# A change to a kernel

A Trainium2 kernel in raw Bass. Each change is traced through the code before it is run; then its result is given, and at the end why.

## The inputs

From the reference program:

~~~python
D_MODEL = 1024
BATCH = 1
SEQ = 1024
DEPTH = 1
ATTN_HEADS = 8
KV_HEADS = 2
HEAD_DIM = 64
ATTN_WIDTH = ATTN_HEADS * HEAD_DIM
KV_WIDTH = KV_HEADS * HEAD_DIM
CONV_CHANNELS = D_MODEL - ATTN_WIDTH
MIX_WIDTH = ATTN_WIDTH + CONV_CHANNELS
IN_WIDTH = ATTN_WIDTH + 2 * KV_WIDTH + 2 * CONV_CHANNELS
CONV_KERNEL = 31
WINDOW = 128
BLOCK = 128
ROPE_THETA = 10000.0
PEER_HEADS = 8
N_KEYS = 128
N_EXPERTS = N_KEYS * N_KEYS
PEER_QDIM = 256
PEER_TOPK = 16
PEER_BLOCK = 128
EPS = 1e-6
NEG = -1e30
kernel_name = "hymba_conformer_swa_peer_block"
_drawn_inputs = setup_inputs
def setup_inputs(seed: int = 0) -> dict:
    key = jax.random.key(seed)
    ks = jax.random.split(key, 20)
    f32 = jnp.float32
    L = DEPTH
    def gain(k, n):
        return (1.0 + 0.02 * jax.random.normal(k, (L, n), f32))
    return {
        "x": jax.random.normal(ks[0], (BATCH, SEQ, D_MODEL), f32),
        "norm_mix_g": gain(ks[1], D_MODEL),
        "w_in": jax.random.normal(ks[2], (L, D_MODEL, IN_WIDTH), f32) * D_MODEL ** -0.5,
        "conv_w": jax.random.normal(ks[3], (L, CONV_KERNEL, CONV_CHANNELS), f32) * CONV_KERNEL ** -0.5,
        "conv_b": 0.02 * jax.random.normal(ks[4], (L, CONV_CHANNELS), f32),
        "conv_ln_g": gain(ks[5], CONV_CHANNELS),
        "conv_ln_b": 0.02 * jax.random.normal(ks[6], (L, CONV_CHANNELS), f32),
        "attn_sinks": 0.5 * jax.random.normal(ks[7], (L, ATTN_HEADS), f32),
        "attn_out_g": gain(ks[8], ATTN_WIDTH),
        "conv_out_g": gain(ks[9], CONV_CHANNELS),
        "w_out": jax.random.normal(ks[10], (L, MIX_WIDTH, D_MODEL), f32) * (0.5 * MIX_WIDTH ** -0.5),
        "norm_ffn_g": gain(ks[11], D_MODEL),
        "peer_w_q": jax.random.normal(ks[12], (L, D_MODEL, PEER_HEADS * PEER_QDIM), f32) * D_MODEL ** -0.5,
        "peer_sub_keys": jax.random.normal(ks[13], (L, PEER_HEADS, 2, N_KEYS, PEER_QDIM // 2), f32) * (PEER_QDIM // 2) ** -0.5,
        "peer_u": jax.random.normal(ks[14], (L, N_EXPERTS, D_MODEL), f32) * D_MODEL ** -0.5,
        "peer_v": jax.random.normal(ks[15], (L, N_EXPERTS, D_MODEL), f32) * 0.5,
        "final_norm_g": (1.0 + 0.02 * jax.random.normal(ks[16], (D_MODEL,), f32)),
    }
def setup_inputs(seed=0):
    import zlib
    import numpy as np
    out = dict(_drawn_inputs(seed))
    spreads = {}
    factors = {'conv_ln_b': 2.792,
     'attn_sinks': 8.0,
     'attn_out_g': 2.986,
     'conv_out_g': 2.864,
     'final_norm_g': 2.86}
    for name, (base, spread) in spreads.items():
        noise = np.random.default_rng([zlib.crc32(name.encode()), seed]).standard_normal(out[name].shape)
        drawn = base * np.exp(spread * noise) if base else spread * noise
        out[name] = __import__('jax').numpy.asarray(drawn.astype(out[name].dtype))
    for name, factor in factors.items():
        out[name] = (out[name] * factor).astype(out[name].dtype)
    return out
~~~

## The kernel

This version passes the check below. Parts that the changes do not touch are left out, as marked.

~~~python
from contextlib import ExitStack
import concourse.bass as bass
from concourse import mybir
P = 128
D = 1024
T = 1024
DK = D // P
NT = T // P
HEADS, KVH, HD = 8, 2, 64
GQ = HEADS // KVH
CONV = 512
CC = CONV // P
# ... lines 13 to 15 left out
NKEY = 128
# ... lines 17 to 20 left out
HALF = T // 2
HT = HALF // P
SUB = 32
HOT = 8
HQ = HOT // 4
BLOCKS = P // HOT
# ... lines 27 to 47 stand in the diff
CH_GATE = (0, 2, 10, 12)
# ... lines 49 to 57 left out
G_EPS = CW + CC * TAPS
G_PI = G_EPS + 1
G_END = G_PI + 1
# ... lines 61 to 63 left out
BF16 = mybir.dt.bfloat16
# ... lines 65 to 74 stand in the diff
    early = ExitStack()
    def sb(name, shape, dt=F32, where=ctx):
        return where.enter_context(nc.sbuf_tensor(name, shape, dt))
    def at(offset, name, shape, dt=F32):
        with ExitStack() as there:
            if offset:
                there.enter_context(nc.sbuf_tensor(f"below_{name}", [P, offset // 4], F32))
            return there.enter_context(nc.sbuf_tensor(name, shape, dt))
    def sem(name):
        return ctx.enter_context(nc.semaphore(name))
    with ctx:
        con = sb("con", [P, C_COS])
        par = sb("par", [P, G_END])
        small = sb("small", [P, 64])
        iota2 = sb("iota2", [P, NKEY, 2], BF16)
        acc = sb("acc", [P, NT, D], where=early)
# ... lines 91 to 110 left out
        HN, MID = 32768, 65536
# ... lines 112 to 117 left out
        xh = [at(MID + 40960, "xh0", [P, DK, HALF], F32R), at(MID + 90592, "xh1", [P, DK, HALF], F32R)]
        xl = [at(MID + 57344, "xl0", [P, DK, HALF], F32R), at(MID + 106976, "xl1", [P, DK, HALF], F32R)]
        i16p = at(MID + 74208, "i16p", [P, NT, HP, TOPK, 2], BF16)
# ... lines 121 to 127 stand in the diff
        hsel = at(MID + 2048, "hsel", [P, HT, P])
        selI = at(MID + 4096, "selI", [P, HT, BLOCKS, 2, HOT], BF16)
# ... lines 130 to 139 left out
        idsE = at(MID + 38912, "idsE", [P, HT, P], U32)
# ... lines 141 to 163 stand in the diff
            st = s16[:, i, :, :].rearrange("p (h s) k -> p h s k", s=2)
# ... lines 165 to 168 left out
        def flat(t):
            return t[:, :, :].rearrange("p n k -> p (n k)")
        def bank2(b):
            return ps[:, b:b + 2, :].rearrange("p b n -> p (b n)")
# ... lines 173 to 178 left out
        def sems(names):
            return [sem(n) for n in names.split()]
# ... lines 181 to 187 left out
        ao_root, ao_rec, ao_scaled, ao_t, ao_mixed, at_ready, at_added = sems(
            "ao_root ao_rec ao_scaled ao_t ao_mixed at_ready at_added")
        wo_ready, h_ready, h_root, h_rec, h_scaled, h_t, hnT_ready = sems(
            "wo_ready h_ready h_root h_rec h_scaled h_t hnT_ready")
# ... lines 192 to 202 stand in the diff
        hot_eq, hot_plain, hot_scaled, gp_ready, gp_free = sems("hot_eq hot_plain hot_scaled gp_ready gp_free")
        gates_out = [sem("gates_out0"), sem("gates_out1")]
        xh_ready, xl_ready = sem("xh_ready"), sem("xl_ready")
        u_in = [sem(f"u_in{k}") for k in range(2)]
# ... lines 207 to 209 left out
        hp_ready, gelu_ready, w_ready, wh_ready, wl_ready = sems("hp_ready gelu_ready w_ready wh_ready wl_ready")
        op_ready, op_free = sems("op_ready op_free")
        f_root, f_ready, fg_in = sems("f_root f_ready fg_in")
# ... lines 213 to 220 left out
        def _(sp):
# ... lines 222 to 235 left out
            sp.dma_start(acc[:, HT:NT, :], x[HALF:T, :].rearrange("(n p) d -> p n d", p=P)).then_inc(x_in[1], 16)
            def load_wq(m):
# ... lines 238 to 254 stand in the diff
                             gbuf[m % 2][:, :, :].rearrange("p (g c) t -> p g (c t)", c=GC)).then_inc(gates_out[m % 2], 16)
# ... lines 256 to 260 left out
            load_x(0)
            load_x(1)
            for m in range(3, HP):
# ... lines 264 to 285 stand in the diff
                for c in range(GC):
                    n = g * GC + c
                    if not first or c >= 2:
# ... lines 289 to 291 left out
                    if not first or c >= VR:
                        sp.wait_ge(vh_ready, n - VR + 1)
                        sp.wait_ge(vl_ready, n - VR + 1)
                    sp.dma_start(v_raw[:, c % VR, :], v_tab[g * GC + c]).then_inc(v_in[c], 16)
                    if c == (0 if first else 1):
# ... lines 297 to 309 stand in the diff
            sp.wait_ge(f_out, 16 * NT)
        @block.gpsimd
        def _(pool):
# ... lines 313 to 316 left out
            for c in (0, 2):
# ... lines 318 to 323 left out
                for k in range(1, TAPS):
# ... lines 325 to 327 left out
                    nc.gpsimd.tensor_tensor(y, y, tap[:, k % 2, :], ALU.add)
                pool.drain()
                pool.sem_inc(conv_pool, 1)
            for m in range(HP):
# ... lines 332 to 357 stand in the diff
                n, k = divmod(q, P)
# ... lines 359 to 379 stand in the diff
                act.wait_ge(xT_in[k], 16)
# ... lines 381 to 404 left out
            def copy_part(j):
                act.wait_ge(part_ready, j + 1)
                t0 = j % 2 * HALF
# ... lines 408 to 496 left out
            def copy_query(m, half):
                act.wait_ge(q_ready, 2 * m + half + 1)
                if m >= 2:
                    act.wait_ge(ks_ready, 2 * (m - 2) + half + 1)
                nc.scalar.copy(qc[:, m % 2, half * HALF:(half + 1) * HALF], ps[:, 2 * (m % 2) + half, :]).then_inc(q_copied, 1)
            for m in range(HP):
                for half in range(2):
# ... lines 504 to 530 stand in the diff
                i, b = divmod(n, BLOCKS)
                m = n * HOT // SUB
                if b * HOT % SUB == 0 and m >= 2:
                    act.wait_ge(gates_out[m % 2], m // 2 * 16)
                for e in range(HQ):
# ... lines 536 to 592 stand in the diff
                    act.wait_ge(v_in[c], 16 * (g + 1))
                    nc.scalar.copy(vh[:, c, :], v_raw[:, c % VR, :]).then_inc(vh_ready, 1)
                    act.wait_ge(hp_ready, n + 1)
                    if not first or c >= 2:
                        act.wait_ge(wl_ready, n - 1)
# ... lines 598 to 605 stand in the diff
                        split_u(g + 1, c - 2)
            def final_squares(n):
                nc.scalar.activation(fjunk[:, :], acc[:, n, :], ACT.Square, accum_out=small[:, n:n + 1])
                act.drain()
            def final_root(n0, n1):
                nc.scalar.activation(small[:, 8 + n0:8 + n1], small[:, n0:n1], ACT.Sqrt, bias=par[:, G_EPS:G_PI],
                                     scale=1.0 / D).then_inc(f_root, 1)
            group(0, first=True)
# ... lines 614 to 627 stand in the diff
                final_root(HT + t, HT + t + 1)
        @block.vector
        def _(dve):
# ... lines 631 to 789 left out
            def pick(p, step):
# ... lines 791 to 849 left out
                elif step == 10:
                    dve.wait_ge(exp_ready, p + 1)
                    nc.vector.tensor_reduce(den[:, 1, :], best[:, :, :], AX.X, ALU.add)
                    dve.drain()
# ... lines 854 to 861 stand in the diff
                elif step in (12, 13):
                    rows = picks[:, :, :, :, :, :].rearrange("p d h c a e -> p (d h c) (a e)")
                    for n in (TOPK, TOPK // 2) if step == 12 else (TOPK // 4, TOPK // 8):
# ... lines 865 to 867 left out
                    if step == 13:
                        last.then_inc(sel_ready, 1)
                        if i < HT:
                            dve.drain()
                            nc.vector.scalar_tensor_tensor(out=idf[:, :], in0=sel3[:, 0, :], scalar=float(NKEY),
                                                           in1=sel3[:, 1, :], op0=ALU.mult, op1=ALU.add)
                            dve.drain()
                            nc.vector.tensor_copy(idsA[:, i, :], idf[:, :])
                            nc.vector.tensor_scalar(idsE[:, i, :], idf[:, :], par[:, G_PI:G_PI + 1], float(i * P * PITCH),
                                                    ALU.add, ALU.add).then_inc(ids_ready, 1)
            def low_wide(hb):
                dve.wait_ge(hx_ready, hb + 1)
                nc.vector.tensor_tensor(lx[hb % 2][:, :, :], xraw[:, hb % 2, :, :], hx[hb % 2][:, :, :].bitcast(F32),
                                        ALU.subtract).then_inc(lx_ready, 1)
            def mark(i, b):
                n = i * BLOCKS + b
                if b == 0:
                    dve.wait_ge(selT_ready, i + 1)
# ... lines 886 to 909 stand in the diff
                dve.wait_ge(uh_ready, n + 1)
# ... lines 911 to 937 stand in the diff
                    nc.vector.tensor_tensor(vl[:, c, :], v_raw[:, c % VR, :], vh[:, c, :].bitcast(F32),
                                            ALU.subtract).then_inc(vl_ready, 1)
                    if c == 0:
                        dve.wait_ge(g_in, 16 * (g + 1))
                    dve.wait_ge(gelu_ready, m + 1)
# ... lines 943 to 976 stand in the diff
                dve.drain()
# ... lines 978 to 992 stand in the diff
# ... lines 993 to 1150 left out
            def key_scores(m):
                for half in range(2):
# ... lines 1153 to 1155 left out
                    for n in range(HT):
                        t0 = half * HALF + n * P
# ... lines 1158 to 1173 left out
            for m in range(HP):
                query(m)
                if m:
# ... lines 1177 to 1183 stand in the diff
                    pe.wait_ge(ks_free, HP)
                for d in range(3):
                    last = nc.tensor.transpose(ps[:, 4, d * P:(d + 1) * P], sel3[:, d, :], ident)
                last.then_inc(selT_ps, 1)
            def hot_block(n):
                b = n % BLOCKS
                pe.wait_ge(hot_plain, n + 1 + RAW)
                pe.wait_ge(hot_scaled, n + 1 + RAW)
# ... lines 1192 to 1225 stand in the diff
                    pe.wait_ge(ul_ready, n + 1)
                    pe.wait_ge(uh_ready, n + 1)
                    if not first or c >= 2:
# ... lines 1229 to 1246 left out
                pe.wait_ge(wl_ready, g * GC + GC)
                for k in range(2):
                    second(k, [GC - 1]).then_inc(op_ready, 1)
                for k in range(2, 8):
# ... lines 1251 to 1258 stand in the diff
_INS = ["x", "norm_mix_g", "w_in", "conv_w", "conv_b", "conv_ln_g", "conv_ln_b", "attn_sinks", "attn_out_g",
        "conv_out_g", "w_out", "norm_ffn_g", "peer_w_q", "peer_sub_keys", "peer_u", "peer_v", "final_norm_g"]
def constants():
# ... lines 1262 to 1266 left out
    half = HD // 2
    for m in range(P):
        first = m % HD < half
# ... lines 1270 to 1279 left out
def kernel(**inputs):
# ... lines 1281 to 1284 left out
    def rows(m):
        return m.reshape(m.shape[0] // P, P, -1).transpose(1, 0, 2)
# ... lines 1287 to 1297 left out
    uX = a["peer_u"][0].reshape(NB, WIDTH, DK, P).transpose(0, 3, 2, 1)
# ... lines 1299 to 1317 left out
~~~

## The check

Each version is built for the chip and then run in the instruction-level simulator with its race detector on. The run must end, and the outputs must be finite and agree with the reference within bounds. A version can fail by a data race, a semaphore race, a deadlock, NaN or inf, wrong values, a read of memory that it has not written, or a refusal by the build. The simulator fills memory that was never written with NaN and refuses most reads of bytes that still belong to an earlier tile. The race detector takes semaphore waits and drains, with what follows from them, as order. Queue order serves between TensorE's matmuls and transposes, except in the row-tile case below; on another engine it does not order a compute instruction's write after an earlier compute instruction's read, whatever the distance. It also counts as data races, when nothing orders them, two engines on one PSUM bank and 32-partition quadrant, reads included; two matmuls from different row tiles of one tiling mode into one bank and quadrant; and two Pool instructions in which different Q7 cores both read or both write the same 16 partitions, the cores being counted from each operand's start partition. A wait on an engine's compute instruction covers its earlier compute instructions. Most reads of SBUF or PSUM bytes last written under another tensor's name are refused, padding included.

## Change 1, to the kernel above

~~~diff
--- before.py
+++ after.py
@@ -27,21 +27,24 @@
 RAW = 4
 ROWS = 2
 ROWS_CREDIT = ROWS * HQ
-BANKS = 4
+BANKS = 2
 WIDE = 4
 NCAND = WIDE * TOPK + (TOPK - WIDE) * WIDE
 STEPS_PICK = 14
-PICK_STEPS = 4
-PICKED = list(range(NT // 2, NT)) + list(range(NT // 2))
-TURN_AT = [STEPS_PICK * (i + 1) // (2 * PICK_STEPS) for i in range(NT // 2)]
+PT = 2
+PICKED = [4, 0, 5, 6, 7, 1, 2, 3]
+TURNED = [p for p in range(NT) if PICKED[p] >= HT]
 GC = 4
 NG = NKEY // GC
 NB = NKEY // 4
 WIDTH = 4 * P
 KH = DK // 2
 PITCH = NKEY * P
-HOT_FROM = NB
-HOTS = 2
+HALVES = 2 * NB
+HOT_SPAN = 3
+EARLY_ROWS = 96
+EARLY_CHUNKS = 8
+ROWS_FROM = 12
 VS = 8
 VR = 2
 PER_GROUP = P // (NG // HT)
@@ -65,10 +68,17 @@
 ALU = mybir.AluOpType
 ACT = mybir.ActivationFunctionType
 AX = mybir.AxisListType
+def picks_done(hb):
+    return min(NT * STEPS_PICK, NT * STEPS_PICK * (hb + 1) // HALVES)
+def half_of_step(k):
+    return next(hb for hb in range(HALVES) if picks_done(hb) > k)
+def share(total, parts, n):
+    return total * n // parts
 def decoder_block(nc, x, xT, w_in, w_out, w_q, keysT, uT, uX, v_tab, consts, params, final_g, out):
     gates = nc.dram_tensor("gates", (NG, P, HALF // SUB, GC, SUB), F32, kind="Internal").ap()
     hidden = nc.dram_tensor("hidden", (HALF, PITCH), F32, kind="Internal").ap()
     hidden_items = hidden.rearrange("t (e o) -> (t e) o", o=1)
+    x_rows = nc.dram_tensor("x_rows", (2, P, DK, HALF), F32, kind="Internal").ap()
     h_rows = nc.dram_tensor("h_rows", (P, NT, D), F32, kind="Internal").ap()
     v_rows = v_tab.rearrange("a b d -> (a b) d")
     ctx = ExitStack()
@@ -121,7 +131,7 @@
         wqbuf = at(MID + 123360, "wqbuf", [P, 2, DK, P])
         wqh = at(MID + 131552, "wqh", [P, 2, DK, P], F32R)
         xraw = at(HN, "xraw", [P, 2, KH, WIDTH])
-        hst = at(HN + 16384, "hst", [P, HT, WIDTH])
+        hst = at(HN + 16384, "hst", [P, 2 * PT, WIDTH])
         hx = [at(HN + 24576, "hx0", [P, KH, WIDTH], F32R), at(MID + 8192, "hx1", [P, KH, WIDTH], F32R)]
         lx = [at(MID + 82400, "lx0", [P, KH, WIDTH], F32R), at(MID + 123360, "lx1", [P, KH, WIDTH], F32R)]
         gA = at(MID, "gA", [P, HT, P])
@@ -141,23 +151,22 @@
         picks = at(MID + 131552, "picks", [P, 2, PH, TOPK // 2, TOPK, 2], BF16)
         sel3 = at(MID + 139744, "sel3", [P, 3, P])
         idf = at(MID + 2048, "idf", [P, P])
-        gbuf = [at(MID + 16384, "gbuf0", [P, NKEY, SUB]), at(16384, "gbuf1", [P, NKEY, SUB])]
-        marks = [at(offset, f"marks{k}", [P, RAW // 2, 2, HOT // 2, NKEY, 2], BF16)
-                 for k, offset in enumerate((MID + 131552, MID + 74208))]
+        gbuf = [at(MID + 90592, "gbuf0", [P, NKEY, SUB]), at(16384, "gbuf1", [P, NKEY, SUB])]
+        marks = at(MID + 106976, "marks", [P, RAW, 2, HOT // 2, NKEY, 2], BF16)
         hot = at(0, "hot", [P, ROWS, 2, HOT, P])
-        vring = [at(offset, f"vring{k}", [P, D]) for k, offset in enumerate(
-            (HN + 8192, HN + 12288, HN + 16384, HN + 20480, MID + 16384, MID + 20480, MID + 127456, MID + 4096))]
+        vring = [at(MID + offset, f"vring{k}", [P, D]) for k, offset in enumerate(
+            (16384, 20480, 24576, 28672, 32768, 74208, 78304, 131552))]
         u_raw = at(HN, "u_raw", [P, 2, D])
         uh = at(HN + 24576, "uh", [P, 2, DK, P], F32R)
-        ul = at(MID + 131552, "ul", [P, 2, DK, P], F32R)
-        v_raw = at(MID + 8192, "v_raw", [P, VR, D])
-        wh = at(MID + 24576, "wh", [P, GC, HALF], F32R)
-        hg = at(MID + 32768, "hg", [P, 2, HALF])
+        ul = at(MID + 82400, "ul", [P, 2, DK, P], F32R)
+        v_raw = at(HN + 8192, "v_raw", [P, VR, D])
+        wh = at(MID + 8192, "wh", [P, GC, HALF], F32R)
+        hg = at(MID + 135648, "hg", [P, 2, HALF])
         vh = at(MID + 40960, "vh", [P, GC, D], F32R)
         vl = at(MID + 57344, "vl", [P, GC, D], F32R)
-        gt = at(MID + 74208, "gt", [P, HALF // SUB, GC, SUB])
-        wl = at(MID + 82400, "wl", [P, GC, HALF], F32R)
-        fg = at(MID + 123360, "fg", [P, D])
+        gt = at(HN + 16384, "gt", [P, HALF // SUB, GC, SUB])
+        wl = at(MID + 123360, "wl", [P, GC, HALF], F32R)
+        fg = at(MID + 90592, "fg", [P, D])
         fjunk = at(HN, "fjunk", [P, D])
         ps = ctx.enter_context(nc.psum_tensor("ps", [P, 8, 512], F32))
         def candidate_sums(i):
@@ -192,11 +201,12 @@
         q_ready, q_copied, ks_ready, ks_free, wqh_ready, wql_ready = sems("q_ready q_copied ks_ready ks_free wqh_ready wql_ready")
         xraw_in = [sem("xraw_in0"), sem("xraw_in1")]
         hx_ready, lx_ready, x_half, h1_ready, h1_free = sems("hx_ready lx_ready x_half h1_ready h1_free")
-        hst_out = [sem(f"hst_out{n}") for n in range(HT)]
+        hst_out = [sem(f"hst_out{n}") for n in range(2 * PT)]
         best_ready, exp_ready, sel_ready, selT_ps, selT_ready = sems("best_ready exp_ready sel_ready selT_ps selT_ready")
         ids_ready = sem("ids_ready")
-        el_in = sem("el_in")
+        el_in = [sem("el_in0"), sem("el_in1")]
         act_ready, wA_ready = sems("act_ready wA_ready")
+        x_out, x_back = sems("x_out x_back")
         rows_out, rows_in = sem("rows_out"), [sem("rows_in0"), sem("rows_in1")]
         v_got = [sem(f"v_got{k}") for k in range(VS)]
         cb_done, a_done = sems("cb_done a_done")
@@ -238,17 +248,21 @@
                 if m >= 2:
                     sp.wait_ge(wql_ready, m - 1)
                 sp.dma_start(wqbuf[:, m % 2, :, :], w_q[m]).then_inc(wq_in_slot[m % 2], 16)
-            def load_x(hb):
-                if hb >= 2:
-                    sp.wait_ge(lx_ready, hb - 1)
+            def load_x(H):
+                if H >= 2:
+                    sp.wait_ge(lx_ready, H - 1)
                 else:
                     sp.wait_ge(xl_ready, 2 * DK)
-                sp.dma_start(xraw[:, hb % 2, :, :],
-                             uX[hb // 2, :, hb % 2 * KH:(hb % 2 + 1) * KH, :]).then_inc(xraw_in[hb % 2], 16)
-            def store_hidden(b):
-                for n in range(HT):
-                    sp.wait_ge(h1_free, b * HT + n + 1)
-                    sp.dma_start(hidden[n * P:(n + 1) * P, b * WIDTH:(b + 1) * WIDTH], hst[:, n, :]).then_inc(hst_out[n], 16)
+                hb = H % HALVES
+                sp.dma_start(xraw[:, H % 2, :, :],
+                             uX[hb // 2, :, hb % 2 * KH:(hb % 2 + 1) * KH, :]).then_inc(xraw_in[H % 2], 16)
+            def store_hidden(B):
+                b = B % NB
+                for n in range(PT):
+                    t = B // NB * PT + n
+                    sp.wait_ge(h1_free, B * PT + n + 1)
+                    sp.dma_start(hidden[t * P:(t + 1) * P, b * WIDTH:(b + 1) * WIDTH],
+                                 hst[:, B % 2 * PT + n, :]).then_inc(hst_out[B % 2 * PT + n], 16)
             def write_gates(m):
                 sp.wait_ge(gp_free, (m + 1) * (SUB // 4) + BANKS)
                 sp.dma_start(gates[:, :, m, :, :].rearrange("g p c t -> p g (c t)"),
@@ -264,22 +278,30 @@
                 load_wq(m)
             sp.wait_ge(h_scaled, NT)
             sp.dma_start(h_rows[:, :, :], acc[:, :, :]).then_inc(rows_out, 16)
-            for b in range(NB):
-                for hb in (2 * b + 2, 2 * b + 3):
-                    if hb < 2 * NB:
-                        load_x(hb)
-                store_hidden(b)
-                if 2 * b >= HOT_FROM:
-                    write_gates(b - HOT_FROM // 2)
-            sp.wait_ge(lx_ready, 2 * NB)
+            for B in range(2 * NB):
+                for H in (2 * B + 2, 2 * B + 3):
+                    if H < 2 * HALVES:
+                        load_x(H)
+                if B == 1:
+                    sp.dma_start(x_rows[0], xh[1][:, :, :].bitcast(F32)).then_inc(x_out, 16)
+                    sp.dma_start(x_rows[1], xl[1][:, :, :].bitcast(F32)).then_inc(x_out, 16)
+                store_hidden(B)
+                for m in range(HALF // SUB):
+                    if NB + (HOT_SPAN * SUB // HOT * (m + 1) - 1) // DK + 1 == B:
+                        write_gates(m)
+                if B == NB + HOT_SPAN * HT * BLOCKS // DK + 1:
+                    for b in range(2):
+                        sp.wait_ge(gates_out[b], 16 * (HALF // SUB // 2))
+                    sp.wait_ge(gp_ready, HT * BLOCKS * HQ + ROWS_CREDIT)
+                    for half in (1, 0):
+                        sp.dma_start(acc[:, half * HT:(half + 1) * HT, :],
+                                     h_rows[:, half * HT:(half + 1) * HT, :]).then_inc(rows_in[half], 16)
+                    sp.wait_ge(hot_scaled, HT * BLOCKS + RAW)
+                    sp.dma_start(xh[1][:, :, :].bitcast(F32), x_rows[0]).then_inc(x_back, 16)
+                    sp.dma_start(xl[1][:, :, :].bitcast(F32), x_rows[1]).then_inc(x_back, 16)
             for c in range(2):
+                sp.wait_ge(lx_ready, 2 * HALVES)
                 sp.dma_start(u_raw[:, c, :], uT[c]).then_inc(u_in[c], 16)
-            for b in range(2):
-                sp.wait_ge(gates_out[b], 16 * (HALF // SUB // 2))
-            sp.wait_ge(gp_ready, HT * BLOCKS * HQ + ROWS_CREDIT)
-            def load_rows(half):
-                sp.dma_start(acc[:, half * HT:(half + 1) * HT, :],
-                             h_rows[:, half * HT:(half + 1) * HT, :]).then_inc(rows_in[half], 16)
             def load_gates(g):
                 sp.dma_start(gt[:, :, :, :], gates[g]).then_inc(g_in, 16)
             def load_group(g, first=False):
@@ -297,13 +319,13 @@
                         if not first:
                             sp.wait_ge(w_ready, g * GC)
                         load_gates(g)
-            sp.wait_ge(h1_ready, NB * HT)
+            for n in range(2 * PT):
+                sp.wait_ge(hst_out[n], 16 * NB)
             load_group(0, first=True)
-            load_rows(1)
-            load_rows(0)
-            sp.dma_start(fg[:, :], final_g.partition_broadcast(P)).then_inc(fg_in, 16)
             for g in range(1, NG):
                 load_group(g)
+            sp.wait_ge(hp_ready, NKEY)
+            sp.dma_start(fg[:, :], final_g.partition_broadcast(P)).then_inc(fg_in, 16)
             for n in range(NT):
                 sp.wait_ge(f_ready, n + 1)
                 sp.dma_start(out[n * P:(n + 1) * P, :], acc[:, n, :]).then_inc(f_out, 16)
@@ -332,26 +354,26 @@
                 pool.wait_ge(wqh_ready, m + 1)
                 nc.gpsimd.tensor_tensor(wql[:, m % 2, :, :], wqbuf[:, m % 2, :, :], wqh[:, m % 2, :, :].bitcast(F32),
                                         ALU.subtract).then_inc(wql_ready, 1)
-            pool.sem_inc(hot_scaled, RAW)
-            for n in range(HT * BLOCKS):
+            def scale_hot(n):
                 i, b = divmod(n, BLOCKS)
                 pool.wait_ge(hot_eq, n + 1)
                 pool.wait_ge(gp_ready, (n + 1) * HQ)
                 gate = selG[:, i, b * HOT:(b + 1) * HOT].rearrange("p (c e) -> p c e", e=2)
                 nc.gpsimd.tensor_tensor(hot[:, b % ROWS, 1, :, :].rearrange("p (c e) k -> p c e k", e=2),
-                                        marks[b % RAW // 2][:, b % 2, 1, :, :, :].rearrange("p c k e -> p c e k"),
+                                        marks[:, b % RAW, 1, :, :, :].rearrange("p c k e -> p c e k"),
                                         gate.unsqueeze(3).to_broadcast([P, HOT // 2, 2, NKEY]),
                                         ALU.mult).then_inc(hot_scaled, 1)
-            def gather_value(c, j):
-                if c and j == 0:
-                    pool.wait_ge(act_ready, c)
-                n, k = divmod(c * PER_GROUP + j, P)
+            def gather_value(q):
+                c, j = divmod(q, PER_GROUP)
+                if c >= 2 and j == 0:
+                    pool.wait_ge(act_ready, c - 1)
+                n, k = divmod(q, P)
+                if k == 0:
+                    pool.wait_ge(hst_out[n % PT], 16 * (NB // 2) * (n // PT + 1))
+                    pool.wait_ge(hst_out[n % PT + PT], 16 * (NB // 2) * (n // PT + 1))
                 nc.gpsimd.indirect_dma_start(
                     out=hsel[:, n, k:k + 1], out_offset=None, in_=hidden_items,
-                    in_offset=bass.IndirectOffsetOnAxis(ap=idsE[:, n, k:k + 1], axis=0)).then_inc(el_in, 16)
-            def gather_values(c):
-                for j in range(PER_GROUP):
-                    gather_value(c, j)
+                    in_offset=bass.IndirectOffsetOnAxis(ap=idsE[:, n, k:k + 1], axis=0)).then_inc(el_in[c % 2], 16)
             def gather_row(q):
                 if q >= VS:
                     pool.wait_ge(cb_done, q - VS + 1)
@@ -359,21 +381,33 @@
                 nc.gpsimd.indirect_dma_start(
                     out=vring[q % VS][:, :], out_offset=None, in_=v_rows,
                     in_offset=bass.IndirectOffsetOnAxis(ap=idsA[:, n, k:k + 1], axis=0)).then_inc(v_got[q % VS], 16)
+            pool.sem_inc(hot_scaled, RAW)
             pool.wait_ge(ids_ready, HT)
-            for n in range(HT):
-                pool.wait_ge(hst_out[n], 16 * NB)
-            gather_values(0)
-            gather_values(1)
-            pool.wait_ge(lx_ready, 2 * NB)
-            pool.wait_ge(hot_scaled, HT * BLOCKS + RAW)
-            for b in range(2):
-                pool.wait_ge(gates_out[b], 16 * (HALF // SUB // 2))
-            for c in range(NG):
-                for j in range(PER_GROUP + VS):
-                    if j < PER_GROUP:
-                        gather_row(c * PER_GROUP + j)
-                    if j >= VS and c + 2 < NG:
-                        gather_value(c + 2, j - VS)
+            pool.wait_ge(sel_ready, NT)
+            early_values = EARLY_CHUNKS * PER_GROUP
+            values = rows = 0
+            for hb in range(HALVES):
+                for n in range(HT * BLOCKS):
+                    if (HOT_SPAN * n + 2) // KH == hb:
+                        scale_hot(n)
+                todo = values + (4 if hb < 8 else 2)
+                while values < min(todo, early_values):
+                    gather_value(values)
+                    values += 1
+                todo = rows + (2 if hb >= 8 else 0)
+                while rows < min(todo, EARLY_ROWS):
+                    gather_row(rows)
+                    rows += 1
+            for g in range(NG):
+                rows_end = EARLY_ROWS + share(HT * P - EARLY_ROWS, NG - 1, min(g + 1, NG - 1))
+                values_end = min(HT * P, early_values + (g + 1) * PER_GROUP)
+                while rows < rows_end or values < values_end:
+                    if rows < rows_end:
+                        gather_row(rows)
+                        rows += 1
+                    if values < values_end:
+                        gather_value(values)
+                        values += 1
         @block.scalar
         def _(act):
             for k in range(DK):
@@ -504,27 +538,27 @@
                     copy_query(m, half)
                 if m + 2 < HP:
                     split_wq(m + 2)
-            def high_u(hb):
-                b = hb // 2
-                act.wait_ge(xraw_in[hb % 2], 16 * (b + 1))
-                if hb == 1:
+            def high_u(H):
+                B = H // 2
+                act.wait_ge(xraw_in[H % 2], 16 * (B + 1))
+                if H == 1:
                     act.wait_ge(ks_ready, 2 * HP)
-                elif hb >= 2 and hb % 2:
-                    act.wait_ge(h1_ready, b * HT)
-                elif hb >= 2:
-                    act.wait_ge(x_half, b)
-                nc.scalar.copy(hx[hb % 2][:, :, :], xraw[:, hb % 2, :, :]).then_inc(hx_ready, 1)
-            def evict(b, n):
-                act.wait_ge(h1_ready, b * HT + n + 1)
-                if b:
-                    act.wait_ge(hst_out[n], 16 * b)
-                nc.scalar.copy(hst[:, n, :], ps[:, n, :]).then_inc(h1_free, 1)
+                elif H >= 2 and H % 2:
+                    act.wait_ge(h1_ready, B * PT)
+                elif H >= 2:
+                    act.wait_ge(x_half, B)
+                nc.scalar.copy(hx[H % 2][:, :, :], xraw[:, H % 2, :, :]).then_inc(hx_ready, 1)
+            def evict(B, n):
+                act.wait_ge(h1_ready, B * PT + n + 1)
+                if B >= 2:
+                    act.wait_ge(hst_out[B % 2 * PT + n], 16 * (B // 2))
+                nc.scalar.copy(hst[:, B % 2 * PT + n, :], ps[:, B % 2 * PT + n, :]).then_inc(h1_free, 1)
             def exps(i):
                 act.wait_ge(best_ready, i + 1)
                 nc.scalar.activation(best[:, :, :], best[:, :, :], ACT.Exp).then_inc(exp_ready, 1)
             def selected(i):
                 act.wait_ge(selT_ps, i + 1)
-                if True:
+                if i < HT:
                     nc.scalar.copy(selI[:, i, :, :, :], ps[:, 4, 0:2 * P].rearrange("p (d b t) -> p b d t", d=2, b=BLOCKS))
                     nc.scalar.copy(selG[:, i, :], ps[:, 4, 2 * P:3 * P]).then_inc(selT_ready, 1)
             def gather(n):
@@ -536,57 +570,64 @@
                     t0 = b * HOT % SUB + e * 4
                     act.wait_ge(gp_ready, n * HQ + e + 1 + ROWS_CREDIT)
                     nc.scalar.copy(gbuf[m % 2][:, :, t0:t0 + 4].rearrange("p i t -> p t i"),
-                                   ps[:, 4 + 2 * (n % 2) + e, :].rearrange("p (t i) -> p t i", t=4)).then_inc(gp_free, 1)
+                                   ps[:, 4 + e, :].rearrange("p (t i) -> p t i", t=4)).then_inc(gp_free, 1)
             def plain(i, b):
                 n = i * BLOCKS + b
                 act.wait_ge(hot_eq, n + 1)
                 act.wait_ge(gp_ready, (n + 1) * HQ)
                 nc.scalar.copy(hot[:, b % ROWS, 0, :, :].rearrange("p (c e) k -> p c e k", e=2),
-                               marks[b % RAW // 2][:, b % 2, 0, :, :, :].rearrange("p c k e -> p c e k")).then_inc(hot_plain, 1)
-            def split_half(hb):
-                if hb < 2 * NB:
-                    high_u(hb)
+                               marks[:, b % RAW, 0, :, :, :].rearrange("p c k e -> p c e k")).then_inc(hot_plain, 1)
+            def split_half(H):
+                if H < 2 * HALVES:
+                    high_u(H)
                     for p in range(NT):
-                        if (p * STEPS_PICK + 6) // PICK_STEPS == hb - 1:
+                        if half_of_step(p * STEPS_PICK + 6) == H - 1:
                             exps(p)
-            def hot_copies(n):
-                if n >= 0:
-                    gather(n)
-                if n + HOTS < HT * BLOCKS:
-                    plain(*divmod(n + HOTS, BLOCKS))
+            def gelu_values(c):
+                act.wait_ge(el_in[c % 2], 16 * PER_GROUP * (c // 2 + 1))
+                hs = flat(hsel)[:, c * PER_GROUP:(c + 1) * PER_GROUP]
+                nc.scalar.activation(hs, hs, ACT.Gelu).then_inc(act_ready, 1)
             split_half(0)
             split_half(1)
-            for h in range(2 * NB):
-                if h == HOT_FROM - 1:
+            for H in range(HALVES):
+                if H % 2:
+                    for n in range(PT):
+                        evict(H // 2, n)
+                if H == HALVES - 1:
                     act.sem_inc(gp_free, BANKS)
                     act.sem_inc(hot_plain, RAW)
                     act.wait_ge(rows_out, 16)
-                n = (h - HOT_FROM) * HOTS
-                if h >= HOT_FROM - 1:
-                    hot_copies(n)
-                if h % 2:
-                    for t in range(HT):
-                        evict(h // 2, t)
-                split_half(h + 2)
-                if h >= HOT_FROM - 1:
-                    hot_copies(n + 1)
-                if h % 2:
-                    for i in range(HT):
-                        if TURN_AT[i] == h // 2:
-                            selected(i)
-            def gelu_values(c):
-                act.wait_ge(el_in, 16 * PER_GROUP * (c + 1))
-                hs = hsel[:, :, :].rearrange("p n k -> p (n k)")[:, bass.ds(c * PER_GROUP, PER_GROUP)]
-                nc.scalar.activation(hs, hs, ACT.Gelu).then_inc(act_ready, 1)
+                split_half(H + 2)
+                for i in range(HT):
+                    if half_of_step((TURNED[i] + 1) * STEPS_PICK - 1) == H:
+                        selected(i)
+            for n in range(ROWS):
+                plain(*divmod(n, BLOCKS))
+            for hb in range(HALVES):
+                H = HALVES + hb
+                for kk in range(KH):
+                    n, r = divmod(hb * KH + kk, HOT_SPAN)
+                    if r == HOT_SPAN - 1 and n < HT * BLOCKS:
+                        gather(n)
+                        if n + ROWS < HT * BLOCKS:
+                            plain(*divmod(n + ROWS, BLOCKS))
+                if H % 2:
+                    for n in range(PT):
+                        evict(H // 2, n)
+                split_half(H + 2)
+                for c in range(EARLY_CHUNKS):
+                    if (6 + 4 * c if c < 2 else 2 + 8 * c) == hb:
+                        gelu_values(c)
             def split_u(g, c):
                 act.wait_ge(u_in[c % 2], 16 * (g * (GC // 2) + c // 2 + 1))
                 nc.scalar.copy(uh[:, c % 2, :, :].rearrange("p k e -> p (k e)"), u_raw[:, c % 2, :]).then_inc(uh_ready, 1)
-            act.wait_ge(h1_ready, NB * HT)
+            act.wait_ge(x_half, 2 * NB)
             split_u(0, 0)
             split_u(0, 1)
-            gelu_values(0)
             def group(g, first=False, last=False):
-                if not first:
+                if first:
+                    act.wait_ge(h1_ready, 2 * NB * PT)
+                else:
                     act.wait_ge(op_ready, g * 8)
                 for c in range(GC):
                     n = g * GC + c
@@ -598,8 +639,8 @@
                     nc.scalar.activation(hg[:, c % 2, :], ps[:, c % 2, :], ACT.Gelu).then_inc(gelu_ready, 1)
                     act.wait_ge(w_ready, n + 1)
                     nc.scalar.copy(wh[:, c, :], hg[:, c % 2, :]).then_inc(wh_ready, 1)
-                    if c == 1 and not last:
-                        gelu_values(g + 1)
+                    if c == 1 and g and EARLY_CHUNKS + g - 1 < NG:
+                        gelu_values(EARLY_CHUNKS + g - 1)
                     if c < 2:
                         split_u(g, c + 2)
                     elif not last:
@@ -614,14 +655,11 @@
             for g in range(1, NG - 1):
                 group(g)
             group(NG - 1, last=True)
-            act.wait_ge(a_done, HT - 1)
+            act.wait_ge(a_done, HT)
             act.wait_ge(ul_ready, NKEY)
-            for n in range(HT - 1):
+            for n in range(HT):
                 final_squares(n)
-            final_root(0, HT - 1)
-            act.wait_ge(a_done, HT)
-            final_squares(HT - 1)
-            final_root(HT - 1, HT)
+            final_root(0, HT)
             for t in range(HT):
                 act.wait_ge(op_free, (NG - 1) * 8 + HT + t + 1)
                 final_squares(HT + t)
@@ -854,8 +892,8 @@
                     nc.vector.reciprocal(den[:, 0, :], den[:, 1, :])
                 elif step == 11:
                     dve.drain()
-                    if 0 < p <= HT:
-                        dve.wait_ge(selT_ps, p)
+                    if any(t < p for t in TURNED):
+                        dve.wait_ge(selT_ps, sum(t < p for t in TURNED))
                     gate = gA[:, i, :] if i < HT else sel3[:, 2, :]
                     nc.vector.tensor_tensor(gate.rearrange("p (h k) -> p h k", h=PH), best[:, :, :],
                                             den[:, 0, :].unsqueeze(2).to_broadcast([P, PH, TOPK]), ALU.mult)
@@ -886,24 +924,13 @@
                 dve.wait_ge(hot_plain, n + 1)
                 dve.wait_ge(hot_scaled, n + 1)
                 nc.vector.tensor_tensor(
-                    marks[b % RAW // 2][:, b % 2, :, :, :, :].rearrange("p d c k e -> p (d c) k e"),
+                    marks[:, b % RAW, :, :, :, :].rearrange("p d c k e -> p (d c) k e"),
                     selI[:, i, b, :, :].rearrange("p d (c e) -> p (d c) e", e=2).unsqueeze(2)
                     .to_broadcast([P, HOT, NKEY, 2]),
                     iota2[:, :, :].unsqueeze(1).to_broadcast([P, HOT, NKEY, 2]), ALU.is_equal).then_inc(hot_eq, 1)
-            for hb in range(2 * NB):
-                low_wide(hb)
-                for k in range(PICK_STEPS * hb, PICK_STEPS * (hb + 1)):
-                    if k < NT * STEPS_PICK:
-                        pick(*divmod(k, STEPS_PICK))
-                if hb >= HOT_FROM:
-                    if hb == HOT_FROM:
-                        dve.drain()
-                    for n in range((hb - HOT_FROM) * HOTS, (hb - HOT_FROM + 1) * HOTS):
-                        mark(*divmod(n, BLOCKS))
-            dve.wait_ge(h1_ready, NB * HT)
             def weights(c):
                 dve.wait_ge(act_ready, c + 1)
-                cs = bass.ds(c * PER_GROUP, PER_GROUP)
+                cs = slice(c * PER_GROUP, (c + 1) * PER_GROUP)
                 nc.vector.tensor_tensor(flat(hsel)[:, cs], flat(hsel)[:, cs], flat(gA)[:, cs], ALU.mult).then_inc(wA_ready, 1)
             def low_u(g, c):
                 n = g * GC + c
@@ -911,27 +938,54 @@
                 nc.vector.tensor_tensor(ul[:, c % 2, :, :].rearrange("p k e -> p (k e)"), u_raw[:, c % 2, :],
                                         uh[:, c % 2, :, :].rearrange("p k e -> p (k e)").bitcast(F32),
                                         ALU.subtract).then_inc(ul_ready, 1)
+            def finish(n):
+                dve.wait_ge(cb_done, (n + 1) * P)
+                nc.vector.tensor_tensor(acc[:, n, :], acc[:, n, :], bank2(6), ALU.add).then_inc(a_done, 1)
+            def combine(q):
+                n, k = divmod(q, P)
+                if q % PER_GROUP == 0:
+                    weights(q // PER_GROUP)
+                    dve.wait_ge(wA_ready, q // PER_GROUP + 1)
+                dve.wait_ge(v_got[q % VS], 16 * (q // VS + 1))
+                w = hsel[:, n, k:k + 1]
+                if k == 0:
+                    if n:
+                        dve.wait_ge(a_done, n)
+                    nc.vector.tensor_scalar(bank2(6), vring[q % VS][:, :], w, None, ALU.mult).then_inc(cb_done, 1)
+                else:
+                    dve.wait_ge(cb_done, q)
+                    nc.vector.scalar_tensor_tensor(out=bank2(6), in0=vring[q % VS][:, :], scalar=w, in1=bank2(6),
+                                                   op0=ALU.mult, op1=ALU.add).then_inc(cb_done, 1)
+                if k == P - 1:
+                    finish(n)
+            for H in range(HALVES):
+                low_wide(H)
+                for k in range(picks_done(H - 1) if H else 0, picks_done(H)):
+                    pick(*divmod(k, STEPS_PICK))
+            dve.drain()
+            dve.wait_ge(x_out, 32)
+            marked = 0
+            for hb in range(HALVES):
+                low_wide(HALVES + hb)
+                while marked < min(HT * BLOCKS, KH * (hb + 1) // HOT_SPAN + 1):
+                    mark(*divmod(marked, BLOCKS))
+                    marked += 1
+                if hb >= ROWS_FROM:
+                    for q in range(share(EARLY_ROWS, HALVES - ROWS_FROM, hb - ROWS_FROM),
+                                   share(EARLY_ROWS, HALVES - ROWS_FROM, hb - ROWS_FROM + 1)):
+                        combine(q)
+            dve.wait_ge(x_half, 2 * NB)
             low_u(0, 0)
             low_u(0, 1)
-            weights(0)
-            def combine(n, e, j, fresh=False):
-                g = e + n * (NG // HT)
-                dve.wait_ge(v_got[j % VS], 16 * (g * (PER_GROUP // VS) + j // VS + 1))
-                w = hsel[:, n, bass.ds(e * PER_GROUP + j, 1)]
-                if j == 0:
-                    dve.wait_ge(wA_ready, g + 1)
-                if fresh:
-                    if n:
-                        dve.wait_ge(a_done, n)
-                    nc.vector.tensor_scalar(bank2(6), vring[j % VS][:, :], w, None, ALU.mult).then_inc(cb_done, 1)
-                else:
-                    dve.wait_ge(cb_done, g * PER_GROUP + j)
-                    nc.vector.scalar_tensor_tensor(out=bank2(6), in0=vring[j % VS][:, :], scalar=w, in1=bank2(6),
-                                                   op0=ALU.mult, op1=ALU.add).then_inc(cb_done, 1)
-            def group(n, e, first=False, last=False):
-                g = e + n * (NG // HT)
-                fresh = isinstance(e, int) and e == 0
-                js = iter(range(PER_GROUP))
+            dve.wait_ge(h1_ready, 2 * NB * PT)
+            for half in range(2):
+                dve.wait_ge(rows_in[half], 16)
+            def group(g, last=False):
+                start, end = (EARLY_ROWS + share(HT * P - EARLY_ROWS, NG - 1, min(n, NG - 1)) for n in (g, g + 1))
+                steps = [share(end - start, GC + 8, n) for n in range(GC + 9)]
+                def rows(step):
+                    for q in range(start + steps[step], start + steps[step + 1]):
+                        combine(q)
                 for c in range(GC):
                     m = g * GC + c
                     dve.wait_ge(vh_ready, m + 1)
@@ -943,34 +997,22 @@
                     nc.vector.tensor_tensor(hg[:, c % 2, :].rearrange("p (s t) -> p s t", t=SUB),
                                             hg[:, c % 2, :].rearrange("p (s t) -> p s t", t=SUB),
                                             gt[:, :, c, :], ALU.mult).then_inc(w_ready, 1)
-                    combine(n, e, next(js), fresh and c == 0)
+                    rows(c)
                     dve.wait_ge(wh_ready, m + 1)
                     nc.vector.tensor_tensor(wl[:, c, :], hg[:, c % 2, :], wh[:, c, :].bitcast(F32),
                                             ALU.subtract).then_inc(wl_ready, 1)
-                    if c == 3 and not last:
-                        weights(g + 1)
                     if c < 2:
                         low_u(g, c + 2)
                     elif not last:
                         low_u(g + 1, c - 2)
                 for k in range(8):
-                    if k < 4 if last else k % 2 == 0:
-                        combine(n, e, next(js))
-                    if last and k < 4:
-                        combine(n, e, next(js))
                     dve.wait_ge(op_ready, g * 8 + k + 1)
                     dst = acc[:, HT + k % HT, (k // HT) * 512:(k // HT + 1) * 512]
                     nc.vector.tensor_tensor(dst, dst, ps[:, 2 + k % 4, :], ALU.add).then_inc(op_free, 1)
-                    if k < 4 if last else True:
-                        combine(n, e, next(js))
-                    if last and k == 3:
-                        finish(n)
+                    rows(GC + k)
                     if last and k == 5:
                         dve.wait_ge(fg_in, 16)
-                        final_tiles(0, HT - 1, 1)
-            def finish(n):
-                dve.wait_ge(cb_done, (n + 1) * P)
-                nc.vector.tensor_tensor(acc[:, n, :], acc[:, n, :], bank2(6), ALU.add).then_inc(a_done, 1)
+                        final_tiles(0, HT, 1)
             def final_tiles(n0, n1, roots):
                 dve.wait_ge(f_root, roots)
                 nc.vector.reciprocal(small[:, 16 + n0:16 + n1], small[:, 8 + n0:8 + n1])
@@ -978,15 +1020,10 @@
                 for n in range(n0, n1):
                     nc.vector.scalar_tensor_tensor(out=acc[:, n, :], in0=acc[:, n, :], scalar=small[:, 16 + n:17 + n],
                                                    in1=fg[:, :], op0=ALU.mult, op1=ALU.mult).then_inc(f_ready, 1)
-            for n in range(HT):
-                group(n, 0, first=n == 0)
-                for e in range(1, NG // HT - (n == HT - 1)):
-                    group(n, e)
-                if n < HT - 1:
-                    finish(n)
-            group(HT - 1, NG // HT - 1, last=True)
-            for n in range(HT - 1, NT):
-                final_tiles(n, n + 1, n - HT + 3)
+            for g in range(NG):
+                group(g, last=g == NG - 1)
+            for n in range(HT, NT):
+                final_tiles(n, n + 1, n - HT + 2)
         @block.tensor
         def _(pe):
             mm = nc.tensor.matmul
@@ -1177,7 +1214,7 @@
                     key_scores(m - 1)
             key_scores(HP - 1)
             def turn_selected(i):
-                pe.wait_ge(sel_ready, i + 1)
+                pe.wait_ge(sel_ready, TURNED[i] + 1)
                 if i:
                     pe.wait_ge(selT_ready, i)
                 else:
@@ -1192,34 +1229,36 @@
                 for e in range(HQ):
                     pe.wait_ge(gp_free, n * HQ + e + 1)
                     for q in range(4):
-                        last = mm(ps[:, 4 + 2 * (n % 2) + e, q * P:(q + 1) * P], hot[:, b % ROWS, 1, e * 4 + q, :],
+                        last = mm(ps[:, 4 + e, q * P:(q + 1) * P], hot[:, b % ROWS, 1, e * 4 + q, :],
                                   hot[:, b % ROWS, 0, e * 4 + q, :], start=True, stop=True)
                     last.then_inc(gp_ready, 1)
-            def hidden_half(hb):
-                b = hb // 2
-                pe.wait_ge(lx_ready, hb + 1)
+            def hidden_half(H):
+                B = H // 2
+                pe.wait_ge(lx_ready, H + 1)
                 for kk in range(KH):
-                    k = hb % 2 * KH + kk
-                    for n in range(HT):
-                        if k == 0 and b:
-                            pe.wait_ge(h1_free, (b - 1) * HT + n + 1)
+                    k = H % 2 * KH + kk
+                    for n in range(PT):
+                        t0 = (H // HALVES * PT + n) * P
+                        if k == 0 and B >= 2:
+                            pe.wait_ge(h1_free, (B - 2) * PT + n + 1)
                         for w, u in ((xh[0], hx), (xh[0], lx), (xl[0], hx)):
-                            last = mm(ps[:, n, :], w[:, k, n * P:(n + 1) * P], u[hb % 2][:, kk, :],
+                            last = mm(ps[:, B % 2 * PT + n, :], w[:, k, t0:t0 + P], u[H % 2][:, kk, :],
                                       start=k == 0 and w is xh[0] and u is hx, stop=k == DK - 1 and w is xl[0])
                         if k == DK - 1:
                             last.then_inc(h1_ready, 1)
                     if k == KH - 1:
                         last.then_inc(x_half, 1)
-                    if hb >= HOT_FROM and kk % 2:
-                        hot_block((hb - HOT_FROM) * HOTS + kk // 2)
-            for hb in range(2 * NB):
-                if hb == HOT_FROM:
-                    pe.sem_inc(gp_ready, ROWS_CREDIT)
-                hidden_half(hb)
-                if hb % 2:
-                    for i in range(HT):
-                        if TURN_AT[i] == hb // 2:
-                            turn_selected(i)
+                    hot, r = divmod((H - HALVES) * KH + kk, HOT_SPAN)
+                    if 0 <= hot < HT * BLOCKS and r == HOT_SPAN - 1:
+                        hot_block(hot)
+            for H in range(HALVES):
+                hidden_half(H)
+                for i in range(HT):
+                    if half_of_step((TURNED[i] + 1) * STEPS_PICK - 1) == H:
+                        turn_selected(i)
+            pe.sem_inc(gp_ready, ROWS_CREDIT)
+            for H in range(HALVES, 2 * HALVES):
+                hidden_half(H)
             def group(g, first=False):
                 for c in range(GC):
                     n = g * GC + c
@@ -1251,8 +1290,9 @@
                     if not first or k >= 4:
                         pe.wait_ge(op_free, g * 8 + k - 3)
                     second(k, range(GC)).then_inc(op_ready, 1)
-            pe.wait_ge(h1_free, NB * HT)
+            pe.wait_ge(h1_free, 2 * NB * PT)
             pe.wait_ge(gp_free, HT * BLOCKS * HQ + BANKS)
+            pe.wait_ge(x_back, 32)
             group(0, first=True)
             for g in range(1, NG):
                 group(g)
~~~

### Trace

1. Hunks in order.
 - Constants: BANKS 4→2, PT=2, a new PICKED order and TURNED, HALVES=2*NB=64, HOT_SPAN=3, EARLY_ROWS=96, EARLY_CHUNKS=8, ROWS_FROM=12.
 - Helpers `picks_done`, `half_of_step`, `share`; DRAM tensor `x_rows`.
 - Layout: hst, gbuf0, marks, vring, ul, v_raw, wh, hg, gt, wl, fg move.
 - Semaphores: four hst_out, el_in split in two, x_out and x_back.
 - SP: two passes of 64 halves, xh1/xl1 saved and restored, rows_in earlier, fg later.
 - Pool: `scale_hot`, early `gather_value` and `gather_row` interleaved per half, then a group loop.
 - ACT: `high_u`, `evict`, `gelu_values` and `plain` follow the two passes.
 - DVE: picks in pass one; marks and early `combine` in pass two; `rows(step)` in groups.
 - PE: `hidden_half` with two token tiles, hot blocks every third k step into banks 4 and 5.

2. Layout, in bytes from MID. xh1 is 90592–106976 and xl1 is 106976–123360. gbuf0 (16384 B) exactly covers xh1. marks is 4·2·4·128·2·2 = 16384 B and exactly covers xl1. The overlap requires the save first: `dve.wait_ge(x_out, 32)` precedes every mark, and ACT's first gbuf0 write follows gp_ready, which follows the hot matrices made from marks. Save before overwrite is ordered.

3. vring slots: 16384 to 36864 is five slots of 4096, 74208 to 82400 two over i16p, and 131552 to 135648 one over picks. hg takes 135648–139744, ending where sel3 starts. Do pick readers still use those bytes? `pool.wait_ge(sel_ready, NT)` comes before any gather, and sel_ready rises on each pick's last instruction. The owners of 16384–36864 are declared in left-out lines.

4. hsel at 2048 overlaps idf. idf's last reader carries `then_inc(ids_ready, 1)`, and Pool waits for ids_ready HT=4. Closed.

5. hidden passes. In pass one B=0..31 fills token tiles 0 and 1, in slots B%2*2+n. Slot 0 gets the even B, 16 stores, 256. `pool.wait_ge(hst_out[n % PT], 16 * (NB // 2) * (n // PT + 1))` for n=0 asks 256, and slot 2 also 256. For n=2 it is 512. Can different stores meet it? `evict` waits `hst_out[...] >= 16 * (B // 2)` before reusing a slot, so one store per slot is in flight. Counts agree.

6. Hot PSUM. Banks 4 and 5 alternate by e, BANKS=2. Block n needs `gp_free >= n*2+e+1`; n=0 needs 1 and 2, which the credit of 2 gives. n=1, e=0 needs 3, the copy of bank 4. The bank reuse is exact. Early combine writes banks 6 and 7, hidden uses 0 to 3; disjoint.

7. Does Pool writing hot over acc follow the rows_out DMA? ACT's `sem_inc(hot_plain, RAW)` stands before `act.wait_ge(rows_out, 16)`, so that chain gives mark(0) no order after rows_out. That order of lines is unchanged, but this does not itself prove an order; it stays an open, lesser doubt.

8. Value gathers and Pool progress in pass two. Pool takes 4 values per half for hb 0–7, then 2, capped at 128. Chunk 2 (q=32) starts at hb=8 and needs act_ready 1, given by gelu 0 at ACT hb=6. Chunk 3 (q=48) starts at hb=16 and needs 2; gelu 1 is at hb=10. Chunk 4 at hb=24 needs 3; gelu 2 is at hb=18. Values do not block.

9. Row gathers. Pool takes 2 rows per half from hb=8, so after half h it has issued 2(h−7). A row q≥8 first does `pool.wait_ge(cb_done, q - VS + 1)`. DVE combines from hb=12, with 96·(hb−11)//52 rows finished after half hb. That is 1.846 per half against Pool's 2, so Pool falls behind DVE. The question is whether DVE's marks tolerate that lag.
 - First trips: Pool hb=12 issues q=8 and 9, needing cb_done 1 and 2. DVE combines q=0 at hb=12 and q=1,2 at hb=13. Marks at hb=13 reach n=4·14//3=18 and need hot_scaled 19, which is RAW 4 plus 15 scales (0..14). Pool at hb=12 has already done scale 16. Clears.

10. Middle trip, DVE hb=38: marks reach 4·39//3=52, needing hot_scaled 53, so scales 0..48. Scale 48 sits at (3·48+2)//4=36 on Pool. Before it Pool must issue rows through hb=35, 56 rows, whose last, q=55, needs cb_done 48. Rows combined before DVE hb=38: 96·26//52=48. It just clears. DVE then combines q=48 (96·27//52=49), so cb_done is 49.

11. DVE hb=39: the bound is 4·40//3+1=54, so mark(53) runs before this half's combines. It does `dve.wait_ge(hot_scaled, n + 1)`, 54, so it needs 50 scales, n=0..49. Scale 49 sits at (147+2)//4=37 on Pool.
 - Pool hb=36 has done scale 48 (146//4=36), so hot_scaled is 4+49=53.
 - Pool rows at hb=36 are q=56 and q=57. q=56 needs cb_done 49: met. q=57 needs 50.
 - cb_done 50 comes from combine(49), which DVE issues in hb=39 after mark(53): share(96,52,27)=49 to share(96,52,28)=51.
 So Pool waits for combine(49) behind mark(53), and DVE waits for scale_hot(49) behind gather_row(57).

12. Can another source break the cycle? hot_scaled rises only by the RAW credit and `scale_hot`'s ALU.mult. cb_done rises only in `combine`, both branches. Each engine's waits stop its own stream, and no timing of DMAs changes the numbers. The cycle is closed on every schedule.

13. Remaining places. Later, hot halves for PE and ACT starve behind the same stop: `plain` needs hot_eq, PE needs hot_scaled. SP then stops on h1_free or lx_ready. The restore of xh1/xl1 waits for `hot_scaled >= 68`, reached never. The group phase, fg over xh1 and gt over hst are not reached.

14. Forecast: the certain fault is the Pool/DVE wait cycle in the second pass near half 39: hot_scaled stays at 53 against 54, cb_done at 49 against 50. The rows_out doubt of step 7 would be met earlier but is only possible, with line order unchanged from the version that passes. The run is expected to hang.

Verdict before the run: it deadlocks (chance of passing: 3 in 100).

### Result

The version deadlocked.

~~~text
DeadlockException: Deadlock detected!
simulate(): machine quiescent with 8 timeline(s) still parked — deadlock:
  Core 0: PL waits for DVE, DVE waits for ACT, ACT waits for PE, PE waits for PL.
  The program has branches, so an instruction said to be still to come may never run.
  Core 0: PL is stuck at I-2406 (RegisterMove, just before kernel.py:381): cb_done (Sem203) is 49 and must be >= 50. DVE I-11148 (TensorScalarPtr, kernel.py:957) would add 1, but comes 4 instructions after I-11142, where DVE is stuck; 462 more instructions would add to it.
  Core 0: DVE is stuck at I-11142 (TensorTensor, kernel.py:918): hx_ready (Sem171) is 103 and must be >= 104. ACT I-7076 (TensorCopy, kernel.py:550) would add 1, but comes 9 instructions after I-7062, where ACT is stuck; 24 more instructions would add to it.
  Core 0: ACT is stuck at I-7062 (TensorCopy, kernel.py:572): gp_ready (Sem208) is 102 and must be >= 103. PE I-19653 (Matmult, kernel.py:1232) would add 1, but comes 4 instructions after I-19649, where PE is stuck; 29 more instructions would add to it.
  Core 0: PE is stuck at I-19649 (EventSemaphore, just before kernel.py:1232): hot_scaled (Sem207) is 53 and must be >= 54. PL I-2410 (TensorTensor, kernel.py:362) would add 1, but comes 3 instructions after I-2406, where PL is stuck; 14 more instructions would add to it.
  Core 0: SP is stuck at I-559 (DMACopy, kernel.py:264): h1_free (Sem175) is 100 and must be >= 101. ACT I-7070 (TensorCopy, kernel.py:555) would add 1, but comes 5
~~~

## Trying a fix

Steps 9 and 11 found it: Pool's row 57 needs `cb_done` 50, at 49, before scale 49. DVE stops slightly earlier than mark(53), at `low_wide(103)`: `hx_ready` 103 of 104, through ACT's `gp_ready` 103 and PE's `hot_scaled` 54. Pool's early rows must follow DVE's rate.

~~~diff
--- before.py
+++ after.py
@@ -395,5 +395,5 @@
                     gather_value(values)
                     values += 1
-                todo = rows + (2 if hb >= 8 else 0)
+                todo = share(EARLY_ROWS, HALVES - ROWS_FROM, hb - ROWS_FROM + 1) + VS
                 while rows < min(todo, EARLY_ROWS):
                     gather_row(rows)
~~~

Through half hb Pool now issues at most VS rows beyond DVE's combines, so its last row needs only combines of that half, while DVE's next need of a later scale comes three halves on. The first rows still start at half 8, eight are out by half 11, and all 96 are out before the groups. DVE never outruns the rows. The remaining risk is a fault in the restore or group phase, which the deadlock hid. Chance of passing: 80 in 100.

The patched version passed the check.

The run confirms the pacing and the restore and group phases behind the stop; the patched version was not run on a chip. The patch cures the fault: rows stay early and interleaved, but Pool's row count through a half is capped at VS above DVE's combines through that half, and the last early row, q=95, moves from half 55 to half 59. "must follow DVE's rate" is too strong: rows of half hb, while a scale still follows them on Pool, only have to need no combine after DVE's half hb+2. No other printed place needs mending.

## Why change 1 failed

The rule comes from the code: in-order streams hang when each waits for an increment that stands behind another's wait. A gather limited by ring credit therefore holds back everything after it on Pool, scales included. The earlier kernel had `pool.wait_ge(hot_scaled, HT * BLOCKS + RAW)` before any row gather, so no scale stood behind one. No timing changes the counts, so a chip would hang too (not run).

The trace in hindsight. Steps 9 to 12 decided it. Step 1 is false in that `hst` moves: it stays at `HN + 16384`, and 2·PT is 4 as HT was. Step 3 is false in "on each pick's last instruction": for `i < HT` the `idf` and id instructions follow, though they do not read `picks`. Step 11 is false in "DVE waits for scale_hot(49) behind gather_row(57)" as to where DVE stops: it stops earlier in the half, in `low_wide(103)`, and the mark(53) wait is real but not reached. Step 13 treats ACT and PE as victims, though they are links of the reported cycle. On step 7's rows_out doubt, the patched version passes with those lines untouched. Step 3's owners rest on left-out lines, and the pass reports no fault there.

To carry over. When ring-limited gathers are interleaved with other work on one queue, compare at each step the cumulative issue count minus the ring depth with the consumer's cumulative count, and follow everything behind the blocked gather back to that consumer, through every engine between. A blocked gather is harmless as long as the consumer reaches the awaited increment before it needs anything behind that gather.
